# A change to a kernel

A Trainium2 kernel in raw Bass. Each change is traced through the code before it is run; then its result is given, and at the end why.

## The inputs

From the reference program:

~~~python
D_MODEL = 1024
BATCH = 1
SEQ = 256
DEPTH = 2
CONV_CH = D_MODEL // 2
CONV_WIDTH = 31
SB_HEADS = 8
SB_HEAD_DIM = 64
SB_WIDTH = SB_HEADS * SB_HEAD_DIM
Q_BLOCK = 128
EV_IN = 2 * CONV_CH + 3 * SB_WIDTH
EV_OUT_IN = CONV_CH + SB_WIDTH
LRU_WIDTH = D_MODEL
LRU_BLOCKS = 8
LRU_BLOCK_SIZE = LRU_WIDTH // LRU_BLOCKS
LRU_CONV_WIDTH = 4
LRU_C = 8.0
N_GROUPS = 4
EXPERTS_PER_GROUP = 4
N_EXPERTS = N_GROUPS * EXPERTS_PER_GROUP
TOP_K = 2
GROUP_SCORE_K = 2
D_FF_EXPERT = 512
MOE_BLOCK = 128
N_EVEN = (DEPTH + 1) // 2
N_ODD = DEPTH // 2
EPS = 1e-6
HEAD_DIM = 64
D_ATTN = 512
N_ATTN_HEADS = D_ATTN // HEAD_DIM
D_SGU = 512
N_SGU_GROUPS = 4
SGU_GROUP_DIM = D_SGU // N_SGU_GROUPS
CHUNK = 128
D_MIX = D_ATTN + D_SGU
D_IN = 3 * D_ATTN + 2 * D_SGU
D_FF = 2816
DILATED_PATTERNS = ((128, 1), (512, 4), (2048, 16))
ROPE_THETA = 500000.0
ROPE_DIM = HEAD_DIM // 4
NEG_INF = -1e30
_first_inputs = second_inputs
_narrow_inputs = second_inputs
_drawn_inputs = setup_inputs
def setup_inputs(seed=0):
    out = dict(first_inputs(seed))
    for name, value in second_inputs(seed + 1).items():
        if name != "x":
            out[name + "_2"] = value
    return out
def setup_inputs(seed=0):
    import zlib
    import numpy as np
    out = dict(_drawn_inputs(seed))
    spreads = {}
    factors = {'od_rg_b': 8.0, 'od_ig_b': 3.741}
    for name, (base, spread) in spreads.items():
        noise = np.random.default_rng([zlib.crc32(name.encode()), seed]).standard_normal(out[name].shape)
        drawn = base * np.exp(spread * noise) if base else spread * noise
        out[name] = __import__('jax').numpy.asarray(drawn.astype(out[name].dtype))
    for name, factor in factors.items():
        out[name] = (out[name] * factor).astype(out[name].dtype)
    return out
~~~

## The kernel

This version passes the check below. Parts that the changes do not touch are left out, as marked.

~~~python
from contextlib import ExitStack
import numpy as np
import concourse.bass as bass
from concourse import mybir
F32 = mybir.dt.float32
F32R = mybir.dt.float32r
ALU = mybir.AluOpType
ACT = mybir.ActivationFunctionType
X = mybir.AxisListType.X
T = 256
D = 1024
KC = D // 128
NE = 16
# ... lines 14 to 24 left out
SHAPES = {
    "x": (1, T, D), "c": (1, D), "mod_w": (2, D, 6 * D), "mod_b": (2, 6 * D),
# ... lines 27 to 39 left out
def constants():
    p = np.arange(128)[:, None]
    f = np.arange(128)[None, :]
    out = {
        "ident": p == f,
# ... lines 45 to 49 left out
        "below": p < f,
        "iota": np.broadcast_to(f, (128, 128)),
        "negdiag": np.where(p < f, 0.0, NEG),
# ... lines 53 to 63 left out
    out["sin"] = np.sin(ang.astype(np.float32))
    i = np.arange(4)[:, None]
    j = np.arange(4)[None, :]
    out["first"] = np.broadcast_to((j < i).astype(np.float32).reshape(1, 16), (128, 16))
# ... lines 68 to 74 stand in the diff
        kg = min(GRAN // n, rows // 128)
        for r in range(0, rows // 128, kg):
            plan.append(((name, idx, r * 128, c0), split, kg, n))
    def by_rows(name, idx, r0, k):
        kg = min(2, k)
        for r in range(0, k, kg):
            plan.append(((name, idx, r0 + r * 128, 0), True, kg, D))
# ... lines 82 to 87 stand in the diff
    def parts(name, order):
        for r in order:
            for half in range(2):
                plan.append(((name, (0,), r, half * 512), True, 4, 512))
    def square(name, idx, c0=0, n=2):
        for half in range(n):
            by_cols(name, idx, D, c0 + half * 512, 512)
    def feed(groups):
        for i, g in enumerate(groups):
            (w1, w3, c0, n), _ = g
            by_cols(*w1, D, c0, n)
            by_cols(*w3, D, c0, n)
# ... lines 100 to 102 left out
    def moe(l):
        for p in range(NP):
            a, b = PAIRS[p]
            by_cols("ex_w1", (l, a), D, 0, 512)
# ... lines 107 to 109 left out
            by_cols("ex_w3", (l, a), D, 0, 512)
            by_cols("ex_w1", (l, b), D, 0, 512)
            by_cols("ex_w3", (l, b), D, 0, 512)
# ... lines 113 to 117 left out
    def odd():
        stage = [(l, v, half) for l, v in MODS[3] for half in range(2)]
        def mod_piece(q, r):
            l, v, half = stage[q - 16]
            plan.append((("mod_w", (l,), 512 * r, v * D + half * 512), False, 4, 512))
        def mod_two(q):
            mod_piece(q, 0)
            mod_piece(q, 1)
        def x(c0, r):
            plan.append((("od_in_w", (0,), 512 * r, c0), True, 4, 512))
        def out(r, half):
            plan.append((("od_out_w", (0,), r, half * 512), True, 4, 512))
        for q in FIRST_MODS:
            mod_two(q)
# ... lines 132 to 137 left out
        mod_two(19)
# ... lines 139 to 141 left out
        mod_two(20)
        x(512, 1)
        mod_two(21)
        out(0, 0)
        out(0, 1)
        out(512, 0)
        out(512, 1)
        for q in LAST_MODS:
# ... lines 150 to 160 stand in the diff
    for l in range(2):
        ffn(l, "ffn1")
        for half in (0, 1, 4, 2, 3):
            by_cols("w_in_2", (l,), D, half * 512, 512)
# ... lines 165 to 169 left out
SHARED = {
    "start_pe": {"cond_T": 1, "rows_T": 4},
    "start_dve": {"identr": 1, "cond": 2, "cols": 4},
    "pads": {"even_pad": 1, "odd_pad": 1},
# ... lines 174 to 180 stand in the diff
         for i, name in enumerate(counts)}
class Weights:
    def __init__(self):
        self.plan = weight_plan()
        self.where = {p[0]: i for i, p in enumerate(self.plan)}
        self.split = [i for i, p in enumerate(self.plan) if p[1]]
        self.nth = {i: m for m, i in enumerate(self.split)}
        self.landed, n = [], [0] * NSLOT
        for i, p in enumerate(self.plan):
            n[i % NSLOT] += 32 if p[0][0] == "gates" else 16
            self.landed.append(n[i % NSLOT])
        self.ahead = self.look_ahead()
# ... lines 193 to 202 left out
MOD_ORDER = sum(MODS, ())
MOD_HALVES = [(l, v, half) for l, v in MOD_ORDER for half in range(2)]
GATES = [q for q, (l, v, half) in enumerate(MOD_HALVES) if v in (2, 5)]
def mod_bank(q):
    if q < 4:
# ... lines 208 to 214 stand in the diff
    return 4 + q % 2 if MOD_HALVES[q][1] == 5 else mod_bank(q)
def norm_bank(j, n):
    return n if j < 2 else 4 + n
class Own:
    def __init__(self, e, sem):
        self.e, self.sem, self.n = e, sem, 0
    def did(self, ins):
        ins.then_inc(self.sem, 1)
        self.n += 1
        return self.n
    def see(self, n=None):
        if n is None:
            n = self.n
        if n > 0:
            self.e.wait_ge(self.sem, n)
def bc(ap, n, axis=1):
    a = ap.unsqueeze(axis)
    shape = list(a.shape)
    shape[axis] = n
    return a.to_broadcast(shape)
# ... lines 235 to 238 left out
def mm(e, o, l, r, start, stop):
    return e.matmul(o, l, r, start=start, stop=stop, skip_group_check=True)
def mm3(e, o, L, R, start, stop):
    mm(e, o, L[0], R[0], start, False)
    mm(e, o, L[0], R[1], False, False)
    return mm(e, o, L[1], R[0], False, stop)
def program(nc, A, out):
    ctx = ExitStack()
    with ctx:
        base = [(nc.sbuf_base + 63) // 64 * 64]
        def sb(name, *shape, dt=F32, at=None):
            where = base[0] if at is None else at
            t = nc.alloc_sbuf_tensor_at(name, [128, *shape], dt, offset=where)
            if at is None:
                base[0] += (4 * int(np.prod(shape)) + 63) // 64 * 64
            return t
        sems = {}
        def S(name):
            name = PLACE.get(name, (name,))[0]
            if name not in sems:
                sems[name] = ctx.enter_context(nc.semaphore("s_" + name))
            return sems[name]
        def V(name, n):
            return S(name), PLACE.get(name, (name, 0))[1] + n
        W = Weights()
        plan = W.plan
        consts = {n: a.shape[1] for n, a in constants().items()}
        cst = sb("cst", sum(consts.values()))
        C, at = {}, 0
        for n, w in consts.items():
            C[n] = cst[:, at:at + w]
            at += w
        ident, ones, eps = C["ident"], C["ones"], C["eps"]
# ... lines 272 to 275 left out
        uT = [sb(f"uT{i}", 2, 4, T, dt=F32R, at=at + 8192 * n) for n, i in enumerate("hl")]
# ... lines 277 to 308 left out
        banks = [ctx.enter_context(nc.psum_tensor(f"bank{i}", [128, 512], F32)) for i in range(8)]
# ... lines 310 to 350 left out
        qT, kT = region(5248, 4, T), region(6272, 4, T)
        L = region(7296, 6, 512)
# ... lines 353 to 385 left out
        def diag(ap, j):
            if j == 2:
                return ap.rearrange("p (m q) -> p m q", q=128)
            return ap.rearrange("p (m n q) -> p m n q", m=2, q=128)[:, :, 0, :]
        def off(ap):
            return ap.rearrange("p (m n q) -> p m n q", m=2, q=128)[:, :, 1, :]
# ... lines 392 to 434 left out
        def sync_program(e):
# ... lines 436 to 440 left out
            for i, (key, is_split, k, n) in enumerate(plan):
                if i == W.where["ev_in_w", (0,), 0, 0] + 5:
                    for dst, src in ((qkg[:, 0, :], A["ev_q_g"][0, :]), (qkg[:, 1, :], A["ev_k_g"][0, :]), (rb[:, :], A["router_b"])):
                        e.dma_start(dst, src.partition_broadcast(128)).then_inc(S("bc"), 16)
                    e.dma_start(rw[:, :, :], A["router_w"].rearrange("(k p) n -> p k n", p=128)).then_inc(S("bc"), 16)
                    e.dma_start(cst[:, 273:], A["constants"][:, 273:]).then_inc(S("bc"), 16)
# ... lines 447 to 500 left out
        def act_split(e, ahead, i, less=0):
# ... lines 502 to 504 left out
        def act_only(e, ahead, i):
            for j in ahead.through(i):
                if j in W.nth:
                    act_round(e, j)
# ... lines 509 to 514 left out
        def dve_split(e, ahead, i, less=0):
# ... lines 516 to 522 left out
        def mod_copy(e, q, copy):
            e.wait_ge(S("used"), mod_used(q))
            if q >= 2:
                e.wait_ge(S("mod_sum"), q - 1)
            copy(mrow[:, q % 2, :], banks[mod_bank(q)][:, :]).then_inc(S("mod_row"), 1)
        def mod_vector(e, own, q):
            l, v, half = MOD_HALVES[q]
            b = banks[sum_bank(q)]
            e.wait_ge(S("mod_sum"), q + 1)
            if q in GATES:
                o = gbc[:, v // 5, half * 512:(half + 1) * 512]
                e.wait_ge(S(f"gate{v // 5}"), 16 * (l + 1))
                e.tensor_tensor(o, b[:, :], o, ALU.add).then_inc(S("mod"), 1)
                return
            h4 = slice(4 * half, 4 * half + 4)
            o = modc[:, l, {0: 0, 1: 1, 3: 2, 4: 3}[v], h4]
            ins = e.tensor_tensor(o, b[:, 0:4], c_modb[:, l, v, h4], ALU.add)
            if v in (1, 4):
                own.did(ins)
                own.see()
                own.did(e.tensor_scalar(o, o, 1.0, None, ALU.add))
                own.see()
                ins = e.tensor_tensor(o, o, (c_mix if v == 1 else c_ffn)[:, l, h4], ALU.mult)
            ins.then_inc(S("mod"), 1)
        def pool_program(e):
            def x_rms(k):
# ... lines 549 to 555 left out
                e.tensor_tensor(small[:, 6:8], small[:, 4:6], C["minushalf"][:, 0:2], ALU.pow).then_inc(S("x_rstd"), 1)
# ... lines 557 to 572 left out
            def power(at, sem):
                e.tensor_tensor(small[:, at + 2:at + 4], small[:, at:at + 2], C["minushalf"][:, 0:2], ALU.pow).then_inc(sem, 1)
# ... lines 575 to 578 left out
            e.wait_ge(S("bc"), 80)
# ... lines 580 to 599 left out
        def act_program(e):
# ... lines 601 to 612 left out
            def copy(o, i):
# ... lines 614 to 622 left out
            def norm_h(j, split):
                scale, shift = norm_scale[j]
                e.wait_ge(S("mod"), norm_mods[j])
# ... lines 626 to 641 left out
            def start():
# ... lines 643 to 646 left out
                for k, names in enumerate(row_parts):
                    at = 0
                    for name in names:
                        src = flat(name)
                        e.dma_start(rows[at:at + src.shape[0], k, :], src).then_inc(S("rows"), 16)
                        at += src.shape[0]
                mod_copy(e, 0, copy)
                norm_x(0)
                for q in range(1, UPTO["norm"]):
                    mod_copy(e, q, copy)
                act_only(e, ahead, W.where["ev_in_w", (0,), 0, 0])
                norm_h(0, True)
                act_split(e, ahead, W.where["ev_in_w", (0,), 0, 0] - 1)
            def even():
# ... lines 661 to 667 left out
                def root(g):
                    e.wait_ge(*V(f"even_ss{g}", 1))
                    e.activation(small[:, 32 + 16 * g:48 + 16 * g], small[:, 32 + 16 * g:48 + 16 * g], ACT.Sqrt, scale=1.0 / 64,
                                 bias=eps).then_inc(S(f"even_sd{g}"), 1)
                def turned(g, dst, b):
                    for pr in range(2):
                        e.wait_ge(*V("even_qkT", 2 * g + pr + 1))
# ... lines 675 to 684 left out
                turned(0, qT, 4)
                root(1)
                projected(2048, vs, 0, S("even_v"))
                turned(1, kT, 2)
                own.did(e.activation(lnc[:, 0:8], c2["lam"], ACT.Abs))
                own.see()
                for par in range(2):
                    p3 = slice(3 * par, 3 * par + 3)
                    for i in range(3 * par, 3 * par + 3):
                        e.wait_ge(*V("even_z", i + 1))
                        ins = e.activation(L[:, i, :], banks[i][:, :], ACT.Abs)
                    own.did(ins)
                    own.see()
                    own.did(e.activation(L[:, p3, :], L[:, p3, :], ACT.Exp, scale=-1.0))
                e.activation(lnc[:, 0:8], lnc[:, 0:8], ACT.Exp, scale=-1.0).then_inc(S("odd_lam"), 1)
                own.see()
# ... lines 701 to 731 stand in the diff
                mod_copy(e, 15, copy)
                norm_h(1, False)
            def moe(l):
                e.wait_ge(S("score"), l + 1)
# ... lines 736 to 740 left out
                act_only(e, ahead, W.where["ex_w1", (l, 0), 0, 0])
                e.wait_ge(S("gates"), l + 1)
                e.activation(gr[:, :, :, 0], v2(sm(384, 32), 16), ACT.Copy).then_inc(S("gr_hi"), 1)
                act_only(e, ahead, W.where["ex_w1", (l, 0), 512, 0])
                def gathered(q, half, bs):
                    for i, b in enumerate(bs):
# ... lines 747 to 753 left out
                def down(p):
                    at = W.where["ex_w2", (l, PAIRS[p][1]), 256, 0]
                    for nh, b in enumerate((2, 3)):
# ... lines 757 to 826 left out
            def odd():
# ... lines 828 to 1028 left out
        def dve_program(e):
# ... lines 1030 to 1033 left out
            def split_only(i):
                for j in ahead.through(i):
                    if j in W.nth:
                        dve_half(e, j, 0)
                        dve_half(e, j, 1)
            def tt(o, a, b, op):
                return e.tensor_tensor(o, a, b, op)
# ... lines 1041 to 1044 left out
            def stt(o, a, s, b, op0, op1):
                return e.scalar_tensor_tensor(out=o, in0=a, scalar=s, in1=b, op0=op0, op1=op1)
# ... lines 1047 to 1061 left out
            def norm_h(j, split, between=None, behind=None):
                scale, shift = norm_scale[j]
                e.wait_ge(S("mod"), norm_mods[j])
# ... lines 1065 to 1088 left out
            def ffn_x(f, n):
# ... lines 1090 to 1095 left out
                stt(o, banks[4 + j][:, :], 0.5, o, ALU.mult, ALU.add).then_inc(S("ffn_x"), 1)
            def out_x(l, part, nh, th):
# ... lines 1098 to 1101 left out
                stt(o, banks[2 * nh + th][:, :], small[:, a:a + 1], o, ALU.mult, ALU.add).then_inc(S("mix_x"), 1)
# ... lines 1103 to 1105 left out
            def residual(stage, name, r, gate, mods, parts=(0, 1)):
                for nh in parts:
# ... lines 1108 to 1110 left out
                    e.wait_ge(S("mod"), mods)
# ... lines 1112 to 1116 left out
            def start():
                e.wait_ge(S("c"), 32)
                e.tensor_copy(identr[:, :], ident).then_inc(S("identr"), 1)
                e.memset(cond32[:, :, :], 0.0).then_inc(S("cond"), 1)
                e.wait_ge(*V("cond_T", 1))
                e.wait_ge(*V("cond", 1))
                e.tensor_copy(cond32[:, :, 0], banks[0][:, 0:8]).then_inc(S("cond"), 1)
                norm_x(0)
                e.wait_ge(*V("rows_T", 4))
                for k in range(4):
                    e.tensor_copy(cols[:, k, 0:row_n[k]], banks[0][:, 128 * k:128 * k + row_n[k]]).then_inc(S("cols"), 1)
                e.wait_ge(*V("cols", 4))
                for q in range(UPTO["norm"]):
                    mod_vector(e, own, q)
                norm_h(0, True, lambda: split_only(W.where["ev_in_w", (0,), 0, 0]))
                split_to(W.where["ev_in_w", (0,), 0, 0] - 1)
            def even():
                cur, taps = [0], [0] * 4
                def conv(n):
                    for k in range(cur[0], min(cur[0] + n, 31)):
                        for c in range(4):
                            if k == 0:
                                ins = ts(eu[:, c, :], upad[:, c, 0:T], c_dw[:, 0, c:c + 1], c_dwb[:, c:c + 1], ALU.mult, ALU.add)
                            else:
                                own.see(taps[c])
                                ins = stt(eu[:, c, :], upad[:, c, k:k + T], c_dw[:, k, c:c + 1], eu[:, c, :], ALU.mult, ALU.add)
                            if k == 30 and c == 3:
                                ins.then_inc(S("even_conv"), 1)
                            else:
                                taps[c] = own.did(ins)
                    cur[0] = min(cur[0] + n, 31)
# ... lines 1148 to 1150 left out
                for i in range(2):
                    e.wait_ge(*V("even_sig", i + 1))
                    tt(upad[:, 2 * i:2 * i + 2, 30:286], eu[:, 2 * i:2 * i + 2, :], two(banks[4 + i][:, :]), ALU.mult
                       ).then_inc(S("even_u"), 1)
                e.wait_ge(*V("even_u", 2))
                e.wait_ge(*V("even_pad", 1))
# ... lines 1157 to 1159 left out
                def head_squares(g):
                    e.wait_ge(*V(("even_q", "even_k")[g], 2))
                    own.did(tt(sv, heads[g], heads[g], ALU.mult))
                    own.see()
                    e.tensor_reduce(ss[g], sv, X, ALU.add).then_inc(S(f"even_ss{g}"), 1)
                def head_norm(g):
                    e.wait_ge(*V(f"even_sd{g}", 1))
                    own.did(e.reciprocal(ss[g], ss[g]))
                    own.see()
                    own.did(tt(heads[g], heads[g], bc(ss[g], 64, 2), ALU.mult))
                    own.see()
                    tt(heads[g], heads[g], bc(qkg[:, g, :], 16), ALU.mult).then_inc(S(f"even_qn{g}"), 1)
                split_to(ev(1024) - 1)
                conv(2)
                split_to(ev(1024))
                conv(2)
                split_to(ev(1536) - 1)
                conv(1)
                split_to(ev(1536))
                e.wait_ge(S("bc"), 80)
                own.did(ts(qkg[:, 0, :], qkg[:, 0, :], 0.125, None, ALU.mult))
                head_squares(0)
                split_to(ev(2048) - 1)
                head_norm(0)
                head_squares(1)
# ... lines 1185 to 1224 stand in the diff
                mod_vector(e, own, 10)
                mod_vector(e, own, 11)
                split_only(out(0, 0))
                e.wait_ge(*V("even_usd", 1))
                own.did(e.reciprocal(sq[:, 0:T], sq[:, 0:T]))
                own.see()
                tt(eu, eu, bc(sq[:, 0:T], 4), ALU.mult).then_inc(S("even_un"), 1)
                split_only(out(0, 1))
                for i in range(2):
                    h2 = slice(2 * i, 2 * i + 2)
                    e.wait_ge(*V("even_uh", i + 1))
                    tt(catT[1][:, h2, :], eu[:, h2, :], catT[0][:, h2, :].bitcast(F32), ALU.subtract).then_inc(S("even_ul"), 1)
                residual("even", "ev_out_w", 0, gbc[:, 0, :], 6, (0,))
                mod_vector(e, own, 12)
                mod_vector(e, own, 13)
# ... lines 1240 to 1242 left out
            def moe(l):
                score, biased = sm(0, 32), sm(32, 32)
                def chain(ins):
                    own.did(ins)
                    own.see()
                e.wait_ge(S("gate_score"), l + 1)
                e.wait_ge(S("bc"), 80)
                chain(tt(v2(biased, 16), v2(score, 16), bc(rb[:, :], 2), ALU.add))
# ... lines 1251 to 1254 left out
                def above(vals, g, gt, ge):
                    v = vals.rearrange("p (g n) -> p g n", g=g)
                    vi, vj = bc(v, 4, 3), bc(v, 4, 2)
# ... lines 1258 to 1262 left out
                    own.see(n)
                    n = own.did(tt(g16(ge), g16(ge), bc(C["first"], g), ALU.mult))
                    yield
                    own.see(n)
                    n = own.did(tt(gt, ge, gt, ALU.max))
                    yield
                    own.see(n)
# ... lines 1270 to 1275 left out
                own.see(sums)
                best = own.did(e.tensor_reduce(gs, ps, X, ALU.max))
                next(by_expert)
                own.see(best)
# ... lines 1280 to 1286 left out
                own.see()
                chain(ts(gm, rank_g[:, 0:8], 1.0, None, ALU.is_lt))
                stt(v8(mask), v8(rank[:, 0:32]), 2.0, bc(gm, 4, 2), ALU.is_lt, ALU.mult).then_inc(S("mask"), 1)
# ... lines 1290 to 1294 left out
                tt(v2(em, 16), v2(em, 16), bc(d_, 16, 2), ALU.mult).then_inc(S("gates"), 1)
# ... lines 1296 to 1298 left out
                stt(pp4, member(place, 4, 0), -1.0, member(place, 4, 1), ALU.add, ALU.add).then_inc(S("place"), 1)
# ... lines 1300 to 1384 left out
                e.wait_ge(S("mod"), 16 + 8 * l)
# ... lines 1386 to 1441 left out
            def odd():
# ... lines 1443 to 1447 left out
                def conv(h):
                    cur = {}
                    for k in range(4):
                        for ch in range(4 * h, 4 * h + 4):
                            sc = c2["cw"][:, k * 8 + ch:k * 8 + ch + 1]
                            if k == 0:
                                e.wait_ge(S("odd_xb"), ch // 2 + 1)
                                ins = ts(xc[:, ch, :], xb[:, ch, 0:T], sc, c2["cb"][:, ch:ch + 1], ALU.mult, ALU.add)
                            else:
                                own.see(cur[ch])
                                ins = stt(xc[:, ch, :], xb[:, ch, k:k + T], sc, xc[:, ch, :], ALU.mult, ALU.add)
                            if k == 3 and ch % 4 == 3:
                                ins.then_inc(S("odd_xc"), 1)
                            else:
                                cur[ch] = own.did(ins)
# ... lines 1463 to 1471 left out
                def rest_of_one(h):
# ... lines 1473 to 1475 left out
                    stt(tn[:, h4, :], xb8[:, h4, :], 1.0, tn[:, h4, :], ALU.add, ALU.mult).then_inc(S("odd_m2"), 1)
# ... lines 1477 to 1490 left out
                e.wait_ge(*V("odd_pad", 1))
# ... lines 1492 to 1572 left out
            def mixer(l):
# ... lines 1574 to 1578 left out
                for n, src in ((0, m_q), (1, m_k)):
                    hv = src.rearrange("p t (h d) -> p t h d", d=64)
                    x1, x2 = hv[:, :, :, 0:8], hv[:, :, :, 8:16]
                    R = [region(7168 + i * 128, 2, 8, 8) for i in range(4)]
# ... lines 1583 to 1589 left out
                    tt(x2, R[2], R[3], ALU.add).then_inc(S("mix_rot"), 1)
                    split_to(win(4) - 1 + n)
                    e.wait_ge(S("mix_rot"), 2 * l + n + 1)
                def rest():
# ... lines 1594 to 1615 left out
                    tt(m_g, m_g, bc(lnb, 2), ALU.add).then_inc(S("sgu_g"), 1)
# ... lines 1617 to 1690 left out
            split_only(first_x[1])
            odd()
# ... lines 1693 to 1697 left out
            def last_ms(th):
                e.wait_ge(S("x_sq"), 11 + th)
                own.did(e.tensor_reduce(small[:, 4 + th:5 + th], small[:, 2 * th:2 * th + 2], X, ALU.add))
                own.see()
# ... lines 1702 to 1704 left out
            for th in range(2):
# ... lines 1706 to 1709 left out
                for nh in range(2):
                    h5 = slice(512 * nh, 512 * nh + 512)
                    stt(xn[:, th, h5], xres[:, th, h5], small[:, 6 + th:7 + th], region(0, D)[:, h5], ALU.mult, ALU.mult
                        ).then_inc(S("fin"), 1)
        def pe_program(e):
# ... lines 1715 to 1731 left out
            def tr(o, i):
                return e.transpose(o, i, ident)
            def tok_major(src, name, idx, c0, bs, chunk_ready=None, first=None):
                for r, i, k, views in pieces(name, idx, D, c0, 512):
                    for th, b in enumerate(bs):
# ... lines 1737 to 1742 left out
            def chan_major(name, idx, c0, n, bs, chunk_ready=None, bank0=None, first=None):
                for r, i, k, views in pieces(name, idx, D, c0, n, whole=False):
# ... lines 1745 to 1752 left out
                                ins = mm3(e, o, [x[:, c, f * 128:(f + 1) * 128] for x in views], [x[:, r + c, :] for x in hT],
                                          r + c == 0 and f % 2 == 0, r + c == KC - 1)
                            if bank0 is not None and f == 1 and n > 256 and r + k == KC and h == 1:
                                ins.then_inc(bank0, 1)
# ... lines 1757 to 1763 stand in the diff
                    e.wait_ge(S("mod_row"), q + 1)
                    if q == 18:
                        e.wait_ge(S("mod"), 17)
                    if q in GATES:
                        ins = mm(e, b[:, :], ones, row, True, True)
                    else:
                        for f in range(4):
                            ins = mm(e, b[:, f:f + 1], row[:, f * 128:(f + 1) * 128], ones[:, 0:1], f == 0, True)
                    ins.then_inc(S("mod_sum"), 1)
                summed[0] = max(summed[0], n)
# ... lines 1774 to 1780 stand in the diff
                        e.wait_ge(S("mod"), q - 1)
                i, k, views = take("mod_w", (l,), 512 * n, v * D + half * 512)
# ... lines 1783 to 1793 stand in the diff
                    e.wait_ge(S("norm_xa"), 2 * j + n // 2 + 1)
                    for i, c in enumerate(cs):
                        for th in range(2):
# ... lines 1797 to 1815 left out
            def start():
                e.wait_ge(S("silu"), 1)
                e.transpose(banks[0][:, 0:8], crow8, ident[0:8, 0:8]).then_inc(S("cond_T"), 1)
                for q in range(4):
                    mod_half(q, 0)
                    mod_half(q, 1)
                    if q == 1:
# ... lines 1823 to 1829 stand in the diff
                                ).then_inc(S("rows_T"), 1)
                mod_sums(UPTO["norm"])
                e.wait_ge(*V("cols", 4))
                norm(0)
            def even():
# ... lines 1835 to 1838 left out
                e.wait_ge(*V("even_q", 2))
                def turn_heads(g, src, b):
                    e.wait_ge(*V(f"even_qn{g}", 1))
# ... lines 1842 to 1856 left out
                turn_heads(1, ks, 2)
                e.wait_ge(*V("even_qk1", 2))
                for par in range(2):
# ... lines 1860 to 1876 stand in the diff
                        ins = mm(e, banks[i][:, :], C["ntri"], L[:, i, :], False, True)
                        if j < 2:
# ... lines 1879 to 1885 stand in the diff
                    for par in range(2):
                        h = 2 * ch + par
                        r = slice(64 * par, 64 * par + 64)
                        i0, i2 = 3 * par + ch // 2, 3 * par + 2
                        mm(e, b[r, c0:c0 + T], vs[:, 0, h * 64:(h + 1) * 64], L[:, i0, (ch % 2) * T:(ch % 2 + 1) * T],
                           ch % 2 == 0, False)
                        ins = mm(e, b[r, c0 + 128:c0 + T], vs[:, 1, h * 64:(h + 1) * 64], L[:, i2, ch * 128:(ch + 1) * 128],
# ... lines 1893 to 1919 stand in the diff
                for c in range(KC):
                    e.wait_ge(S("norm_ha" if c % 2 else "norm_hv"), 4 * (1 + 2 * l) + max(c // 2, 1) + 1)
                    for th in range(2):
                        ins = mm(e, banks[0][:, th * NE:(th + 1) * NE], hf[:, c, th * 128:(th + 1) * 128], rw[:, c, :],
                                 c == 0 and th == 0, c == KC - 1)
                ins.then_inc(S("score"), 1)
                e.wait_ge(S("mod_row"), UPTO[("m0", "odd")[l]])
# ... lines 1927 to 1933 left out
                m0, m1 = (mask[:, NE * th:NE * (th + 1)] for th in range(2))
                mm(e, b[:, 0:16], C["below"], m0, True, False)
                mm(e, b[:, 16:32], ones, m0, False, False)
                mm(e, b[:, 16:32], C["below"], m1, False, False)
                for m_ in (m0, m1):
                    ins = mm(e, member(b[:, 0:32], 4, 1).rearrange("p (t h) j -> p t h j", t=2), ones,
                             bc(member(m_, 2, 0), 2), False, m_ is m1)
                ins.then_inc(S("counted"), 1)
                for n, part_ in enumerate((m0, m1)):
                    for k in range(2):
                        ins = mm(e, banks[0][:, 32:40].rearrange("p (h j) -> p h j", j=4), ones, member(part_, 2, k),
                                 n + k == 0, n + k == 2)
                ins.then_inc(S("counted"), 1)
                def gather(p, half, bs):
                    if p:
                        e.wait_ge(S("hot_pool"), hot_n(l, p))
                    for n in range(2):
                        if p == 0 and n == 1:
                            e.wait_ge(S("tok_lo"), 4 * l + 4)
                        for i, b in enumerate(bs):
                            for c in range(2):
                                ch = 4 * half + 2 * i + c
                                for th in range(2):
                                    ins = mm(e, banks[b][:, c * 2 * CAP:(c + 1) * 2 * CAP],
# ... lines 1958 to 1961 left out
                def turn_hot(p):
                    g = G[p // 2 % 2][:, :, p % 2 * CAP:(p % 2 + 1) * CAP]
                    for th in range(2):
                        gates = gr[:, th, 8 * (p // 4):8 * (p // 4) + 8, :].rearrange("p (b j) c -> p b j c", b=2)[:, :, p % 4, :]
                        mm(e, two(banks[1][0:CAP, 256:260]), g[:, th, :], gates, th == 0, th == 1)
# ... lines 1967 to 1980 left out
                def turn_hidden(p, m, b):
                    e.wait_ge(S("moe_u"), 16 * l + 2 * p + m + 1)
                    for f in range(4):
                        ins = e.transpose(banks[b][:, f * CAP:(f + 1) * CAP], muf[0:CAP, f * 128:(f + 1) * 128],
                                          ident[0:CAP, 0:CAP])
# ... lines 1986 to 2003 left out
                def scatter(p):
                    e.wait_ge(S("hot_T"), NP * l + p + 1)
                    if p == 0:
                        e.wait_ge(S("mod"), 16 + 8 * l)
# ... lines 2008 to 2018 left out
                e.wait_ge(S("mod_row"), UPTO[("m0", "odd")[l]])
# ... lines 2020 to 2058 left out
                with e.If(e.value_load(flag[0:1, 0:1])):
# ... lines 2060 to 2063 left out
                    for ex in range(NE):
                        if ex:
                            e.wait_ge(S(f"late{l}_u"), 2 * ex)
                        for i in range(4):
                            e.wait_ge(S(f"late{l}_w{i}"), 16 * (2 * ex + 1) if i < 2 else 16 * (ex + 1))
                            for f in range(4):
                                o = banks[2 * (i // 2) + f // 2][:, (f % 2) * T:(f % 2 + 1) * T]
                                for c in range(4):
                                    ins = mm(e, o, w[i][:, c, f * 128:(f + 1) * 128], hf[:, 4 * (i % 2) + c, :],
# ... lines 2073 to 2075 left out
                        for j in range(4):
# ... lines 2077 to 2079 left out
                            for f in range(4):
                                e.wait_ge(S(f"late{l}_w{f // 2}"), 32 * (ex + 1))
                                ins = mm(e, banks[4 + j][:, :], u[:, f, th * 128:(th + 1) * 128],
# ... lines 2083 to 2085 left out
            def odd():
# ... lines 2087 to 2102 left out
                def gates(h):
# ... lines 2104 to 2110 left out
                    for ch in range(4 * h, 4 * h + 4):
# ... lines 2112 to 2114 left out
                                      [x[:, ch, :] for x in catT], n == 0, True)
                        if ch % 4 < 3:
                            ins.then_inc(S("odd_gate"), 1)
                        else:
# ... lines 2119 to 2127 stand in the diff
                def last_y():
                    gates(1)
                    mod_sums(20)
                project(D, (4, 5), (lambda: mod_sums(17), nothing), lambda c: (S("norm_lo"), 2 + c // 4 + 1))
                project(D + 512, (6, 7), (lambda: mod_sums(18), last_x))
                e.wait_ge(S("odd_xb"), 4)
                project(0, (6, 7), (lambda: mod_two(19), last_y))
                e.wait_ge(S("odd_gy"), 2)
                project(512, (6, 7), (lambda: mod_two(20), lambda: mod_two(21)))
                mod_sums(21)
# ... lines 2138 to 2140 left out
                mod_sums(22)
# ... lines 2142 to 2146 left out
                for q in LAST_MODS:
                    mod_two(q)
                norm(3)
            def ffn(f):
                l, pre = FFN[f]
                t = FFN_TURN[f]
                def down(g):
                    nf = 4 if g < 5 else 2
                    e.wait_ge(S("ffn_row"), f + 1)
                    for r in range(0, nf, 2):
                        i, k, views = take(pre + "_w_down_2", (l,), g * 512 + r * 128, 0)
                        e.wait_ge(S("ffn_ul"), u_n(f, g, r // 2))
                        for n, j in enumerate(LAST_DOWN[f] if g == 5 else range(4)):
# ... lines 2160 to 2169 left out
                def spread():
                    e.wait_ge(S("ffn_dg"), f + 1)
                    for half in range(2):
                        for th in range(2):
                            ins = mm(e, banks[4][:, half * T + th * 128:half * T + (th + 1) * 128], ones, dg[:, th, :],
# ... lines 2175 to 2357 left out
    for n, shape in SHAPES.items():
# ... lines 2359 to 2373 left out
~~~

## The check

Each version is built for the chip and then run in the instruction-level simulator with its race detector on. The run must end, and the outputs must be finite and agree with the reference within bounds. A version can fail by a data race, a semaphore race, a deadlock, NaN or inf, wrong values, a read of memory that it has not written, or a refusal by the build. The simulator fills memory that was never written with NaN and refuses most reads of bytes that still belong to an earlier tile.

## Change 1, to the kernel above

~~~diff
--- before.py
+++ after.py
@@ -68,7 +68,7 @@
     return {n: np.ascontiguousarray(a, dtype=np.float32) for n, a in out.items()}
 MODS = (((0, 1), (0, 0)), ((0, 2), (0, 3), (0, 4), (1, 0)), ((1, 1), (0, 5)), ((1, 2), (1, 3), (1, 4), (1, 5)))
 FIRST_MODS, LAST_MODS = (16, 17, 18), (22, 23)
-UPTO = {"start": 2, "norm": 4, "z": 8, "R": 10, "o": 12, "x1": 14, "m0": 16, "odd": 24}
+UPTO = {"norm": 4, "m0": 16, "odd": 24}
 def weight_plan():
     plan = []
     def by_cols(name, idx, rows, c0, n, split=True):
@@ -82,6 +82,9 @@
     def mod(l, v):
         for half in range(2):
             by_cols("mod_w", (l,), D, v * D + half * 512, 512, False)
+    def mod_of(q):
+        l, v, half = MOD_HALVES[q]
+        by_cols("mod_w", (l,), D, v * D + half * 512, 512, False)
     def mods(stage):
         for l, v in MODS[stage]:
             mod(l, v)
@@ -150,11 +153,14 @@
             mod_two(q)
     mods(0)
     square("ev_in_w", (0,), 0, 5)
-    mods(1)
+    for q in (4, 5, 6, 7, 8, 9):
+        mod_of(q)
     parts("ev_out_w", (512,))
-    mod(*MODS[2][0])
+    for q in (10, 11, 12, 13):
+        mod_of(q)
     parts("ev_out_w", (0,))
-    mod(*MODS[2][1])
+    for q in (14, 15):
+        mod_of(q)
     moe(0)
     odd()
     moe(1)
@@ -174,7 +180,7 @@
     "even_pe": {"even_qkT": 4, "even_z": 6, "even_R": 6, "even_o": 2, "even_mean": 1, "even_var": 1},
     "even_act": {"even_sig": 2, "even_q": 2, "even_k": 2, "even_sd0": 1, "even_qk0": 2, "even_sd1": 1, "even_v": 2,
                  "even_qk1": 2, "even_ln": 2, "even_w": 6, "even_oh": 2, "even_usq": 1, "even_usd": 1, "even_uh": 2},
-    "even_dve": {"even_u": 2, "even_ss0": 1, "even_qn0": 1, "even_ss1": 1, "even_qn1": 1, "even_L": 6, "even_d": 6,
+    "even_dve": {"even_u": 2, "even_ss0": 1, "even_qn0": 1, "even_ss1": 1, "even_qn1": 1, "even_L": 6,
                  "even_ol": 2, "even_conv": 1, "even_uc": 1, "even_un": 1, "even_ul": 2},
 }
 PLACE = {name: (shared, sum(list(counts.values())[:i])) for shared, counts in SHARED.items()
@@ -208,7 +214,7 @@
         return 4 + q
     if q == 18:
         return 1
-    return (6 if q < 10 else 2 if q < 14 else 4 if q < 16 else 2) + q % 2
+    return (6 if q < 8 else 2 if q < 14 else 4 if q < 16 else 2) + q % 2
 def sum_bank(q):
     if q == 18:
         return 2
@@ -701,31 +707,35 @@
                 for par in range(2):
                     p3 = slice(3 * par, 3 * par + 3)
                     e.activation(L[:, p3, :], L[:, p3, :], ACT.Ln, bias=1.0).then_inc(S("even_ln"), 1)
-                for n, i in enumerate((2, 0, 1, 5, 3, 4)):
-                    d = diag(L[:, i, :], i % 3)
-                    e.wait_ge(*V("even_d", n + 1))
-                    if i % 3 < 2:
-                        e.activation(off(L[:, i, :]), off(banks[i][:, :]), ACT.Exp)
-                    e.activation(d, d, ACT.Exp).then_inc(S("even_w"), 1)
+                    mod_copy(e, 4 + par, copy)
+                for i in (0, 2, 1, 3, 5, 4):
+                    e.wait_ge(*V("even_R", 3 * (i // 3) + (3 if i % 3 else 2)))
+                    e.activation(L[:, i, :], banks[i][:, :], ACT.Exp).then_inc(S("even_w"), 1)
+                act_only(e, ahead, out(512, 0))
+                mod_copy(e, 6, copy)
                 for i in range(2):
                     e.wait_ge(*V("even_o", i + 1))
                     e.activation(catT[0][:, 4 + 2 * i:6 + 2 * i, :], two(banks[i][:, :]), ACT.Copy
                                  ).then_inc(S("even_oh"), 1)
-                act_only(e, ahead, out(512, 0))
+                mod_copy(e, 7, copy)
                 act_only(e, ahead, out(512, 1))
+                mod_copy(e, 8, copy)
+                mod_copy(e, 9, copy)
                 act_only(e, ahead, out(0, 0))
+                mod_copy(e, 10, copy)
+                mod_copy(e, 11, copy)
                 act_only(e, ahead, out(0, 1))
                 e.wait_ge(*V("even_uc", 1))
                 e.activation(usq, eu, ACT.Square).then_inc(S("even_usq"), 1)
                 e.wait_ge(*V("even_var", 1))
                 e.activation(sq[:, 0:T], banks[1][:, 0:T], ACT.Sqrt, scale=1.0 / 512, bias=eps).then_inc(S("even_usd"), 1)
+                mod_copy(e, 12, copy)
                 e.wait_ge(*V("even_un", 1))
                 seen = [own.did(e.activation(eu[:, c, :], eu[:, c, :], ACT.Silu, scale=c2["ln_g"][:, c:c + 1],
                                              bias=c2["ln_b"][:, c:c + 1])) for c in range(4)]
                 for i in range(2):
                     own.see(seen[2 * i + 1])
                     e.activation(catT[0][:, 2 * i:2 * i + 2, :], eu[:, 2 * i:2 * i + 2, :], ACT.Copy).then_inc(S("even_uh"), 1)
-                mod_copy(e, 12, copy)
                 mod_copy(e, 13, copy)
                 norm_x(1)
                 mod_copy(e, 14, copy)
@@ -1185,40 +1195,26 @@
                 split_to(ev(2048))
                 head_norm(1)
                 conv(9)
-                for q in range(4, UPTO["z"]):
-                    mod_copy(e, q, e.tensor_copy)
-                    conv(1)
-                    if q > 4:
-                        mod_vector(e, own, q - 1)
                 for par in range(2):
                     e.wait_ge(*V("even_ln", par + 1))
                     for i in range(3 * par, 3 * par + 3):
-                        seen = own.did(stt(L[:, i, :], banks[i][:, :], 0.0, L[:, i, :], ALU.max, ALU.add))
-                        own.see(seen)
-                        d = diag(L[:, i, :], i % 3)
-                        tt(d, d, bc(C["below"], d.shape[1]), ALU.mult).then_inc(S("even_L"), 1)
-                mod_vector(e, own, 7)
+                        stt(L[:, i, :], banks[i][:, :], 0.0, L[:, i, :], ALU.max, ALU.add).then_inc(S("even_L"), 1)
+                mod_vector(e, own, 4)
+                mod_vector(e, own, 5)
+                conv(3)
+                split_only(out(512, 0))
                 conv(2)
-                for n, i in enumerate((2, 0, 1, 5, 3, 4)):
-                    d = diag(L[:, i, :], i % 3)
-                    e.wait_ge(*V("even_R", 3 * (n // 3) + 3))
-                    tt(d, diag(banks[i][:, :], i % 3), bc(C["negdiag"], d.shape[1]), ALU.add).then_inc(S("even_d"), 1)
-                mod_copy(e, 8, e.tensor_copy)
-                conv(1)
-                mod_copy(e, 9, e.tensor_copy)
-                conv(1)
                 for i in range(2):
                     c2_ = slice(4 + 2 * i, 6 + 2 * i)
                     e.wait_ge(*V("even_oh", i + 1))
                     tt(catT[1][:, c2_, :], two(banks[i][:, :]), catT[0][:, c2_, :].bitcast(F32), ALU.subtract
                        ).then_inc(S("even_ol"), 1)
+                split_only(out(512, 1))
+                mod_vector(e, own, 6)
+                mod_vector(e, own, 7)
+                conv(4)
                 mod_vector(e, own, 8)
                 mod_vector(e, own, 9)
-                conv(2)
-                mod_copy(e, 10, e.tensor_copy)
-                split_only(out(512, 0))
-                mod_copy(e, 11, e.tensor_copy)
-                split_only(out(512, 1))
                 conv(31)
                 e.wait_ge(*V("even_mean", 1))
                 stt(eu, bc(banks[0][:, 0:T], 4), -1.0 / 512, eu, ALU.mult, ALU.add).then_inc(S("even_uc"), 1)
@@ -1757,7 +1753,7 @@
                     ins.then_inc(S("used"), 1)
                     if first is not None and r == 0:
                         first()
-            made, summed = [0], [0]
+            summed = [0]
             def mod_sums(n):
                 for q in range(summed[0], n):
                     b, row = banks[sum_bank(q)], mrow[:, q % 2, :]
@@ -1774,7 +1770,7 @@
             def mod_half(q, n):
                 l, v, half = MOD_HALVES[q]
                 b = banks[mod_bank(q)]
-                if n == 0 and q not in FIRST_MODS:
+                if n == 0 and q not in FIRST_MODS and q not in (8, 9):
                     e.wait_ge(*V("cond", 2))
                     if q >= UPTO["norm"]:
                         mod_sums(q - 1)
@@ -1783,11 +1779,9 @@
                 for c in range(k):
                     ins = mm(e, b[32 * c:32 * c + 32, :], cond32[:, 4 * n + c, :], views[0][:, c, :], n == 0, n > 0)
                 ins.then_inc(S("used"), 1)
-            def mods_to(point):
-                for q in range(made[0], UPTO[point]):
-                    mod_half(q, 0)
-                    mod_half(q, 1)
-                made[0] = UPTO[point]
+            def mod_two(q):
+                mod_half(q, 0)
+                mod_half(q, 1)
             def norm(j):
                 for n, cs in enumerate(NORM_PAIRS):
                     e.wait_ge(S("norm_xv"), 2 * j + n // 2 + 1)
@@ -1823,7 +1817,6 @@
                         e.wait_ge(S("cst"), 16)
                     if q:
                         mod_sums(q)
-                made[0] = UPTO["norm"]
                 e.wait_ge(S("rows"), row_dmas)
                 for k in range(4):
                     e.transpose(banks[0][:, 128 * k:128 * k + row_n[k]], rows[0:row_n[k], k, :], ident[0:row_n[k], 0:row_n[k]]
@@ -1860,17 +1853,22 @@
                     r = slice(64 * par, 64 * par + 64)
                     for j in range(2):
                         for m in range(2):
-                            ins = mm(e, banks[3 * par + j][:, m * T:(m + 1) * T], kT[r, 2 * j + m, 0:128],
-                                     qT[r, 2 * j + m, :], m == 0, m == 1)
-                        ins.then_inc(S("even_z"), 1)
+                            mm(e, banks[3 * par + j][:, m * T:(m + 1) * T], kT[r, 2 * j + m, 0:128],
+                               qT[r, 2 * j + m, :], m == 0, False)
+                        mm(e, diag(banks[3 * par + j][:, :], j), ident, bc(C["negdiag"], 2), False, True
+                           ).then_inc(S("even_z"), 1)
                     for m in range(4):
-                        ins = mm(e, banks[3 * par + 2][:, m * 128:(m + 1) * 128], kT[r, m, 128:256], qT[r, m, 128:256],
-                                 m == 0, m == 3)
-                    ins.then_inc(S("even_z"), 1)
+                        mm(e, banks[3 * par + 2][:, m * 128:(m + 1) * 128], kT[r, m, 128:256], qT[r, m, 128:256],
+                           m == 0, False)
+                    mm(e, diag(banks[3 * par + 2][:, :], 2), ident, bc(C["negdiag"], 4), False, True
+                       ).then_inc(S("even_z"), 1)
                 e.wait_ge(*V("even_sig", 2))
-                mods_to("z")
-                mod_sums(UPTO["z"])
+                mod_two(4)
+                mod_two(5)
+                mod_sums(5)
                 for par in range(2):
+                    if par:
+                        mod_sums(6)
                     for j in (2, 0, 1):
                         i = 3 * par + j
                         e.wait_ge(*V("even_L", max(i, 3 * par + 2) + 1))
@@ -1879,7 +1877,8 @@
                             ins = mm(e, off(banks[i][:, :]), C["nones"],
                                      L[:, 3 * par + 2, j * 256:(j + 1) * 256].rearrange("p (m q) -> p m q", q=128), False, True)
                         ins.then_inc(S("even_R"), 1)
-                mods_to("R")
+                mod_two(6)
+                mod_two(7)
                 for ch in range(4):
                     b, c0 = banks[ch // 2], (ch % 2) * T
                     e.wait_ge(*V("even_w", 5 + ch // 2))
@@ -1893,27 +1892,32 @@
                                  False, True)
                     if ch % 2:
                         ins.then_inc(S("even_o"), 1)
-                mod_sums(UPTO["R"])
-                mods_to("o")
+                mod_two(8)
+                mod_two(9)
+                mod_sums(8)
                 e.wait_ge(*V("even_ol", 2))
                 part("ev_out_w", 512, 0, True, False)
-                e.wait_ge(S("mod"), UPTO["R"])
+                mod_sums(9)
+                e.wait_ge(S("mod"), 8)
                 part("ev_out_w", 512, 1, True, False)
-                mod_sums(UPTO["o"])
+                mod_two(10)
+                mod_two(11)
                 e.wait_ge(*V("even_conv", 1))
                 for c in range(4):
                     ins = mm(e, banks[0][:, 0:T], ones, eu[:, c, :], c == 0, c == 3)
                 ins.then_inc(S("even_mean"), 1)
+                mod_two(12)
                 e.wait_ge(*V("even_usq", 1))
                 for c in range(4):
                     ins = mm(e, banks[1][:, 0:T], ones, usq[:, c, :], c == 0, c == 3)
                 ins.then_inc(S("even_var"), 1)
-                mods_to("x1")
+                mod_two(13)
                 part("ev_out_w", 0, 0, False, True, lambda c: V("even_ul", c // 2 + 1))
-                mod_sums(UPTO["x1"])
+                mod_sums(14)
                 part("ev_out_w", 0, 1, False, True)
                 e.wait_ge(S("even_x"), 2)
-                mods_to("m0")
+                mod_two(14)
+                mod_two(15)
                 norm(1)
             def moe(l):
                 e.wait_ge(S("bc"), 80)
@@ -2119,9 +2123,6 @@
                             ins.then_inc(S("used"), 1)
                 def nothing():
                     pass
-                def mod_two(q):
-                    mod_half(q, 0)
-                    mod_half(q, 1)
                 def last_x():
                     gates(0)
                     mod_sums(19)
~~~

### Trace

Step 1, the hunks in order.
- `UPTO` keeps only "norm", "m0" and "odd".
- `mod_of(q)` is added, and the plan becomes q4..9, ev_out 512, q10..13, ev_out 0, q14, q15.
- `even_d` leaves the shared `even_dve` counter.
- `mod_bank` sends q8, q9 to banks 2, 3 instead of 6, 7.
- ACT takes mod copies 4..11 from DVE. It does a whole-bank Exp into `L` in order 0,2,1,3,5,4, and copy 12 moves up.
- DVE loses the "below" multiply, the negdiag add and its copies; vectors, convs and splits are reordered.
- PE: `mod_two` replaces `mods_to`, `mod_half` skips its waits for q8 and q9, and z gains an ident × negdiag matmul. Sums and halves are interleaved anew.
- `odd` loses its local `mod_two`.

Step 2, plan against takes. MOD_HALVES gives q4,5=(0,2), q6,7=(0,3), q8,9=(0,4), q10,11=(1,0), q12,13=(1,1), q14,15=(0,5). PE takes 4,5,6,7,8,9, ev_out 512 halves 0 and 1, then 10,11,12,13, ev_out 0 halves 0 and 1, then 14,15. That is the plan's order exactly. `mod_of` reads MOD_HALVES only when `weight_plan()` is called from Weights, after the module list exists.

Step 3, the mask as a matmul. After the z matmuls, `mm(e, diag(...), ident, bc(C["negdiag"], 2), False, True)` runs. For j<2 the output is [128,2,128] and the moving operand is [128,2,128]; for j=2 both are [128,4,128]. All are 512 columns or fewer, F32, SBUF into one bank. m=0 starts the bank and clears its bits; m=1 overwrites its clear columns; the mask finds bits set and adds, as the Trainium skill's PSUM page states for a matmul without first_mm. `even_z` rides on the last matmul, three per par, six in all.

The z matmuls use 64 rows and the mask 128, in one bank. Is that the row-tile collision? The skill describes it for different row tiles of one tiling mode. Here the 64-row and the full-row matmuls are of different tiling modes, so that rule is not met.

Step 4, who writes negdiag before PE reads it? Only columns from 273 come by the later DMA counted in `bc`, and negdiag probably lies there. DVE does `e.wait_ge(S("bc"), 80)` before `head_squares(0)` and `head_norm(0)`; PE waits `even_qn0`/`even_qn1` in `turn_heads` before z. The chain orders the read.

Step 5, the arithmetic. On masked entries z is about NEG: Abs is large, Exp(-large) is 0, Ln(1) is 0, and max(NEG,0)+0 is 0. That equals the old product with "below", the same p<f. After R the masked entry stays about NEG and Exp gives 0, as with the old add. For j<2, diag and off together cover the 512 columns, so one Exp per bank replaces two. The value of NEG is in a line left out; only an infinite one would make 0·NEG a NaN, and the reference uses -1e30.

Step 6, the Exp order. PE signals R in order 2,0,1 then 5,3,4. i=0 waits 2 (L[0] was read by R of 2 and 0); i=2 waits 3, when both `nones` matmuls have read L[2]; i=1 waits 3; i=3 waits 5; i=5 and i=4 wait 6. No L row is overwritten early. PE's ch 0 needs L rows 0, 3, 2, 5, and `even_w` 5 covers 0,2,1,3,5; ch 2 waits 6. Bank 0's Exp is inside 5 and bank 1's too, so the output matmuls may start those banks.

Step 7, shared counters. Increments must follow the dictionary order. DVE: L six, ol two, conv, uc, un, ul. Printed conv counts total 19 before ol and 23 before `conv(31)`; the old ones were 22 and 24, so conv does not finish sooner. ACT: ln, w, oh, usq, usd, uh. PE: z, R, o, mean, var. All match.

Step 8, PSUM banks of the mods.
- q6 in bank 6 waits mod ≥5, so vector 4 has read it; q7 in bank 7 waits mod ≥6.
- q8 and q9 skip the waits. Banks 2 and 3 were last read by the Exps i=2, 3, and PE has passed `even_w` 6; DVE's max reads are covered by `even_L`. Clean.
- q10 waits mod ≥9 and q11 mod ≥10, covering vectors 8 and 9; q12 waits 11 and q13 waits 12.
- `part` 512,1 waits mod 8. The bank assignment is left out, but the old wait of 10 matched q8, q9 in banks 6, 7, and 8 matches q6, q7 there now.

Step 9, `mrow`. Copy q waits mod_sum ≥ q-1, so the sum of q-2 has read the same row: q=4 waits 3, q=8 waits 7, q=12 waits 11. With one engine copying, `mod_row` rises in q order.

Step 10, deadlock, first part. PE does halves 4, 5 (mod 3, 4 given at start), then sum 4, which needs ACT copy 4. ACT makes it after Ln of par 0, which needs only z. Copy 5 follows Ln of par 1, and sum 5 precedes R of par 1. DVE has issued all six L, then vectors 4 and 5, releasing halves 6 and 7. `even_w` needs only R. PE then consumes q8 and q9 without waiting on any copy, so the slot of out(512,0) frees although ACT's `act_only(out(512,0))` stands before copy 6. Sums 6, 7 then get copies 6 and 7. No cycle.

Step 11, second part. Sum 8 needs copy 8, after `act_only(out(512,1))`, which needs nothing later. Half 11 triggers sum 9 and waits mod 10 from vector 9; copy 9 needs mod_sum 8. ACT then does `act_only(out(0,0))` before copy 10, whereas PE's q12 needs sum 10, hence copy 10. With two pieces per q, out(0,0) lies four pieces after q12's first, so fewer than five slots would jam. NSLOT is left out; the old order put `act_only(out(0,1))` ahead of `even_usq` and thus of q12, five pieces apart, which already needed six.

Step 12, third part. Half 12 makes sum 10, and vector 10 follows uc. Vector 11 needs sum 11, made in half 13 after `even_usq`; ACT's usq needs only `even_uc`, issued before vector 10. Half 13 then waits mod 12, which vector 11 gives. Copy 12 needs mod_sum 11, present before un. Copy 13 needs mod_sum 12; sums 12, 13 come after part 0,0, and vectors 12, 13 follow residual part 0. Halves 14 and 15 wait 13 and 14. It drains.

Step 13, remaining names. `mods_to`, `made` and `even_d` have no printed use left; `UPTO` is read only under kept keys in printed lines. `mod_two` is now defined in the enclosing `pe_program`, so `odd` still finds it.

Step 14, weighing. No fault was found. The riskiest access is the unguarded write of q8 and q9 into banks 2 and 3, closed by `e.wait_ge(*V("even_w", 5 + ch // 2))` reaching 6. Residual doubt lies in left-out lines: NSLOT, look-ahead and NEG. The forecast is a pass.

Verdict before the run: it passes the check (chance of passing: 83 in 100).

### Result

The version passed the check. It also gave the right result on a Trainium2 chip.

## Why change 1 passed

A near version failed with a data race:

~~~text
RaceCondition: Single-core race (core 0)
WRITE(arena_70) without proper synchronization with prior op READ(arena_70) which is PE instruction #463, but this WRITE is only synchronized with PE instructions through #461.
Prior Instruction I-9144 :  PE Matmult out=[dt.float32@bank0_set+128:[[512, 128], [256, 2], [1, 128]]] in=[dt.float32@arena_70_set+8320:[[12320, 128], [1, 256]], dt.float32@cst_49_set+401:[[1473, 128], [1, 128]]] start_tensor_calc=False stop_tensor_calc=True tile_size=(128, 128) tile_position=(0, 0)  update:S[s_even_pe]++1
[cut]
~~~

From that version to this one:

~~~diff
--- before.py
+++ after.py
@@ -709,6 +709,6 @@
                     e.activation(L[:, p3, :], L[:, p3, :], ACT.Ln, bias=1.0).then_inc(S("even_ln"), 1)
                     mod_copy(e, 4 + par, copy)
-                for n, i in enumerate((2, 0, 1, 5, 3, 4)):
-                    e.wait_ge(*V("even_R", n + 1))
+                for i in (0, 2, 1, 3, 5, 4):
+                    e.wait_ge(*V("even_R", 3 * (i // 3) + (3 if i % 3 else 2)))
                     e.activation(L[:, i, :], banks[i][:, :], ACT.Exp).then_inc(S("even_w"), 1)
                 act_only(e, ahead, out(512, 0))
~~~

The easiest break is the Exp that reads bank 2 and overwrites `L[:, 2, :]`. PE makes R in the order `for j in (2, 0, 1)`. The `ntri` matmul reads only `L[:, i, :]`, but for j<2 the `nones` matmul also reads `L[:, 3 * par + 2, ...]`. So rows 2 and 5 stay in use until all three R of their par are done, and `even_R` must reach 3 and 6. The line that keeps this is `e.wait_ge(*V("even_R", 3 * (i // 3) + (3 if i % 3 else 2)))`: i=2 waits 3, i=5 waits 6, while 0 and 3 need only 2 and 5.

The near version ran i=2 first, on `n + 1`, that is 1. The message names as prior read PE #463, whose output is the strided half of `bank0` and whose inputs are `arena_70` and a constant: the `nones` matmul of j=0. The write was ordered only through #461, likely R of j=2. The writing instruction is cut; likely it is the Exp of i=2.

In the earlier kernel DVE waited `3 * (n // 3) + 3` before adding negdiag, and ACT waited `even_d`. The rule comes from the code and the message: a write over a row that matmuls read must wait for every reader. The chip result was right for this version; the near version on a chip is not run.

The trace in hindsight. The forecast was right. Step 6 decided it: it ties i=2 to both `nones` readers and gives the right waits 2, 3, 3, 5, 6, 6. Its words "L[0] was read by R of 2 and 0" are false: L[0] is read only by R of 0, and wait 2 is right because R of 0 is the second increment. The `even_w`, `mod` and conv counts (19 and 23, against 22 and 24) recount correctly.

Steps 4, 5 and 11 leaned on left-out lines: the place of negdiag, the value of NEG, and NSLOT. The pass and the chip result settle that none of these, nor the 64-row with 128-row matmuls of step 3, spoils this run.

To carry over. When an elementwise pass overwrites a matmul operand and the wait that guarded it moves to another engine, list every matmul that reads each row, including those that make other outputs, and set the wait to the last of them.
